# A state-space layer followed by gated sparse latent attention over 256 tokens

A Trainium2 kernel in Tile, and a series of changes to it. Each change is traced through the code, then its result is given.

The kernel works through a list of weight units. `Stream` loads each unit on `nc.sync` into one of four `raw` slots, splits it into high and low F32R parts, and calls the unit's `pe` function for the TensorE matmuls into PSUM. Most other work, such as convolutions, norms, gates and attention heads, sits in generators that `run` advances by one yield per unit, in the order of `self.active` and then of `self.behind`. The three 32 KiB tags of `big` are reused from phase to phase, while `d2` holds the working tiles of the heads. Tile derives the waits between conflicting accesses from the order in which the code writes them, and hands out tile slots at first writes.

## The inputs

The reference program's inputs, by name, type and shape:

~~~text
x: float32 [1, 256, 2048]
ssd_w_in: float32 [1, 2048, 10304]
ssd_conv_w: float32 [1, 4, 6144]
ssd_conv_b: float32 [1, 6144]
ssd_dt_bias: float32 [1, 64]
ssd_a_log: float32 [1, 64]
ssd_d_skip: float32 [1, 64]
ssd_norm_g: float32 [1, 4096]
ssd_w_out: float32 [1, 4096, 2048]
dsa_w_in: float32 [1, 2048, 4944]
dsa_q_norm_g: float32 [1, 512]
dsa_kv_norm_g: float32 [1, 256]
dsa_w_uq: float32 [1, 512, 4096]
dsa_w_uk: float32 [1, 32, 256, 128]
dsa_w_uv: float32 [1, 32, 256, 128]
dsa_w_idx_q: float32 [1, 512, 1024]
dsa_w_out: float32 [1, 4096, 2048]
ln_g: float32 [2, 2048]
ln_b: float32 [2, 2048]
~~~

## The kernel

This version passes the check below. Parts that the changes do not touch are left out, as marked.

~~~python
import math
from contextlib import ExitStack
import concourse.bass as bass
import concourse.tile as tile
from concourse import mybir
from concourse.masks import make_identity
from concourse._compat import with_exitstack
F32 = mybir.dt.float32
F32R = mybir.dt.float32r
I32 = mybir.dt.int32
AF = mybir.ActivationFunctionType
ALU = mybir.AluOpType
PSUM = bass.MemoryType.PSUM
P = 128
T = 256
D = 2048
KT = D // P
NG = 8
NH1 = 64
NH2 = 32
NIX = 16
ALPHA = 4.0 ** 0.25
LN_EPS = 1e-5
RMS_EPS = 1e-6
ATT_SCALE = 128.0 ** -0.5
BIG = 1.5e38
GONE = -3.4e38
MAGIC = 1597463007.0
# ... lines 29 to 31 left out
PC_CONV = 0
PC_NORM = 240
PC_SKIP = 272
PC_LNG = 304
PC_LNB = 320
PC_QG = 336
PC_KVG = 340
PC_N = 342
RAW = 4
SPLIT = 4
DT_AT = 4
ON_ACT = 1
EARLY = 8
HELD = 6
LAST = 8
AHEAD = 2
MOVING, STILL, KEYS, TWO = range(4)
class Unit:
    def __init__(self, src, width, pe, use):
        self.src, self.width, self.pe, self.use = src, width, pe, use
class Stream:
    def __init__(self, nc, wraw, whi, wlo):
        self.nc, self.wraw, self.whi, self.wlo = nc, wraw, whi, wlo
        self.units, self.starts, self.active, self.behind = [], {}, [], []
        self.raws, self.parts, self.halfway = {}, {}, {}
        self.pos = self.ready = 0
        self.limit = 1 << 30
        self.homes = {}
        self.wide = 0
        self.extra = {}
    def add(self, src, width, pe, use):
        self.units.append(Unit(src, width, pe, use))
        return len(self.units) - 1
    def side(self, i, gen, behind=False):
        self.starts.setdefault(i, []).append((behind, gen))
    def load(self, i):
        if i < len(self.units):
            u = self.units[i]
            r = self.wraw.tile([P, 1024], F32, tag="raw", name=f"raw{i}")
            dst = r[:, :u.width]
            if len(u.src.shape) == 3:
                dst = dst.rearrange("p (b c) -> p b c", b=u.src.shape[1])
            self.nc.sync.dma_start(dst, u.src)
            self.raws[i] = r
    def convert_halves(self, i):
        r = self.raws.pop(i)
        h, l = self.parts[i] = self.places(i)
        for k in range(2):
            c = slice(k * 512, (k + 1) * 512)
            self.nc.scalar.activation(h[:, c], r[:, c], AF.Copy)
            self.nc.vector.tensor_sub(l[:, c], r[:, c], h[:, c].bitcast(F32))
        self.ready += 1
# ... lines 84 to 96 left out
    def places(self, i):
        u = self.units[i]
        if i in self.homes:
            pool, o = self.homes[i]
            t = [pool.tile([P, 1088], F32R, tag=k, name=f"{k}{i}") for k in ("hi", "lo")]
        else:
            o = 16 if u.use == STILL else 0
            t = [pool.tile([P, 1088], F32R, tag=k, name=f"{k}{i}")
                 for pool, k in ((self.whi, "hi"), (self.wlo, "lo"))]
        if u.use == KEYS:
            return [a[:, 32:1056].rearrange("p (a b) -> p a b", a=2) for a in t]
        if u.use == TWO:
            return [a[:, o + 16:o + 720].rearrange("p (a b) -> p a b", a=2)[:, :, 0:336] for a in t]
        return [a[:, o:o + u.width] for a in t]
    def finish(self, i, eng):
        if i in self.halfway:
            eng.tensor_sub(*self.halfway.pop(i))
        self.load(i + RAW)
    def start(self, i):
        assert i == self.ready
        self.convert(i, None, later=True)
        self.ready += 1
    def convert_to(self, end, eng=None):
        while self.ready < min(end, self.limit):
            self.convert(self.ready, eng or self.nc.vector)
            self.ready += 1
    def run(self, end):
        while self.pos < end:
            i = self.pos
            self.convert_to(i + SPLIT)
            self.wide = self.extra.get(i, self.wide)
            self.units[i].pe(*self.parts.pop(i))
            for behind, (fn, *a) in self.starts.pop(i, []):
                (self.behind if behind else self.active).append(fn(*a))
            self.active = [g for g in self.active if next(g, self) is not self]
            self.behind = [g for g in self.behind if next(g, self) is not self]
            self.pos += 1
    def drain(self):
        for g in self.active + self.behind:
            for _ in g:
                pass
        self.active, self.behind = [], []
@with_exitstack
def trunk_kernel(ctx: ExitStack, tc: tile.TileContext, x, xt, w1, wdt, dtp, prm, wo1,
# ... lines 141 to 143 left out
    cpool = ctx.enter_context(tc.tile_pool(name="cpool", bufs=1))
    big = ctx.enter_context(tc.tile_pool(name="big", bufs=1))
    wraw = ctx.enter_context(tc.tile_pool(name="wraw", bufs=RAW))
    whi = ctx.enter_context(tc.tile_pool(name="whi", bufs=SPLIT))
    wlo = ctx.enter_context(tc.tile_pool(name="wlo", bufs=SPLIT))
    dram = ctx.enter_context(tc.tile_pool(name="dram", bufs=1, space=bass.MemoryType.DRAM))
    p_acc = ctx.enter_context(tc.tile_pool(name="p_acc", bufs=3, space=PSUM))
    p_y = ctx.enter_context(tc.tile_pool(name="p_y", bufs=2, space=PSUM))
    p_m = ctx.enter_context(tc.tile_pool(name="p_m", bufs=2, space=PSUM))
    p_s = ctx.enter_context(tc.tile_pool(name="p_s", bufs=1, space=PSUM))
    st = Stream(nc, wraw, whi, wlo)
    v = nc.vector
    def acc_tile(name):
        return p_acc.tile([P, 512], F32, tag="acc", name=name)
    def y_tile(name):
        return p_y.tile([P, 512], F32, tag="y", name=name)
    def m_tile(name):
        return p_m.tile([P, 512], F32, tag="m", name=name)
    def s_tile(name):
        return p_s.tile([P, 512], F32, tag="s", name=name)
    xT = big.tile([P, KT, 2 * T], F32R, tag="A", name="xT")
    scr = big.tile([P, 8192], F32, tag="C", name="scr")
    xr = scr[:, 0:4096].rearrange("p (k t) -> p k t", k=KT)
    w_dt = scr[:, 4096:5120].rearrange("p (k c) -> p k c", k=KT)
    par = cpool.tile([P, PC_N], F32, tag="par", name="par")
    convh = par[:, PC_CONV:PC_CONV + 240]
    dtb = cpool.tile([P, 2], F32, tag="dtb", name="dtb")
    ident = cpool.tile([P, P], F32, tag="ident", name="ident")
    make_identity(nc, ident)
    cmask = cpool.tile([P, 384], F32, tag="cmask", name="cmask")
# ... lines 174 to 177 left out
    yg = [big.tile([P, KT, 2 * T], F32R, tag="B", name="yg0"), None]
    def rsqrt(pool, dst, val, n, w, tag):
        t = pool.tile([n, w], F32, tag=tag, name=tag)
        v.tensor_scalar(dst.bitcast(I32), val.bitcast(I32), -0.5, MAGIC, op0=ALU.mult,
                        op1=ALU.add)
        for k in range(3):
            v.tensor_mul(t, dst, dst)
            v.scalar_tensor_tensor(t, t, -0.5, val, op0=ALU.mult, op1=ALU.mult)
            v.scalar_tensor_tensor(dst, t, 1.5, dst, op0=ALU.add, op1=ALU.mult)
    def rsqrt1_steps(dst, val, t):
        v.tensor_scalar(dst.bitcast(I32), val.bitcast(I32), -0.5, MAGIC1, op0=ALU.mult,
                        op1=ALU.add)
# ... lines 190 to 199 left out
    def now(gen):
        for _ in gen:
            pass
    ssd = ExitStack()
    sp1 = ssd.enter_context(tc.tile_pool(name="sp1", bufs=1))
    sp2 = ssd.enter_context(tc.tile_pool(name="sp2", bufs=2))
    sp3 = ssd.enter_context(tc.tile_pool(name="sp3", bufs=3))
    selr = sp1.tile([P, 2, P], F32R, tag="selr", name="selr")
# ... lines 208 to 213 left out
    acs_d = dram.tile([NH1, T], F32, tag="acs_d", name="acs_d")
    dtk = sp1.tile([P, 2, NH1], F32, tag="dtk", name="dtk")
    ask = sp1.tile([P, 2, NH1], F32, tag="ask", name="ask")
    p_dt = y_tile("p_dt")
    def small(k, n=P):
        return scr[:, 5120 + P * k:5120 + P * k + n]
    def dt_steps():
# ... lines 221 to 261 left out
        yg[1] = big.tile([P, KT, 2 * T], F32R, tag="C", name="yg1")
        yield
    def stream_w(half, cell, name):
        def pe(h, l):
            if half == 0:
                cell["ps"] = acc_tile(name)
            ps, xs = cell["ps"], cell["x"][0]
            first, second = (1, 0) if half else (0, 1)
            n, st.wide = T + st.wide, 0
            for lo in (first, second):
                for k in range(8):
                    kt = half * 8 + k
                    last = half == 1 and lo == second and k == 7
                    wt = (l if lo else h)[:, k * P:(k + 1) * P]
                    for c in (range(1) if lo else range(2)):
                        nc.tensor.matmul(ps[:, 0:n], wt, xs[:, kt, c * T:c * T + n],
                                         start=(kt == 0 and not lo and c == 0),
                                         stop=last and c == (1 - lo), skip_group_check=True)
                        n = T
        return pe
    def times_x(cell, ks, w, c, kt, first=False, last=False):
        for j, k in enumerate(ks):
            n, st.wide = T + st.wide, 0
            nc.tensor.matmul(cell["ps"][:, 0:n], w[:, k * P:(k + 1) * P],
                             xcell[0][:, kt + j, c * T:c * T + n], start=first and j == 0,
                             stop=last and j == len(ks) - 1, skip_group_check=True)
    def stream_both(q):
        def pe(h, l):
            for b, cell in enumerate(two):
                if q == 0:
                    cell["ps"] = acc_tile(f"acc_two{b}")
                ks = range(4 * b, 4 * b + 4)
                times_x(cell, ks, h, 0, 4 * q, first=q == 0)
                times_x(cell, ks, h, 1, 4 * q)
                times_x(cell, ks, l, 0, 4 * q)
        return pe
# ... lines 298 to 315 left out
    G = [dict() for _ in range(NG)]
    MS = {}
    def conv_steps(g, kind, ci, cc, cell):
        ps = cell["ps"][:, 0:T]
        acc = sp3.tile([P, T], F32, tag="cacc", name=f"ca{cc}")
        def w(k):
            return convh[:, cc * 5 + k:cc * 5 + k + 1]
# ... lines 323 to 329 left out
        if kind == "x":
            dst = sp2.tile([P, T], F32, tag="xs", name=f"xs{g}_{ci}", bufs=12)
        else:
            dst = sp1.tile([P, T], F32, tag=kind, name=f"{kind}{g}")
# ... lines 334 to 338 left out
    def z_steps(g, ci, cell):
        ps = cell["ps"][:, 0:T]
        zs = sp2.tile([P, T], F32, tag="zs", name=f"zs{g}_{ci}", bufs=4)
        nc.scalar.activation(zs, ps, AF.Tanh, scale=0.5)
        yield
        v.scalar_tensor_tensor(zs, zs, 1.0, ps, op0=ALU.add, op1=ALU.mult)
        G[g][("z", ci)] = zs
        yield
    def cb_steps(g):
# ... lines 348 to 352 left out
        cm = sp2.tile([P, 384], F32, tag="cbm", name=f"cbm{g}")
# ... lines 354 to 356 left out
    def abc_steps(g, c):
        h = g * 8 + 2 * c
        a = sp3.tile([P, 2, T], F32, tag="abc", name=f"abc{h}")
        nc.gpsimd.dma_start(a, acs_d[h:h + 2, :].rearrange("(o h) t -> o h t", o=1)
                            .broadcast_to([P, 2, T]))
        G[g][("abc", c)] = a
        yield
    def m_steps(g, c):
        a = G[g].pop(("abc", c))
        es = []
        for k in range(2):
            hh = g * 8 + 2 * c + k
            e = sp3.tile([P, 384], F32, tag="E", name=f"E{hh}")
            for s, o in ((0, 0), (1, 256)):
# ... lines 371 to 373 left out
                else:
                    v.tensor_scalar(dst, src, ask[:, s, hh:hh + 1], 0.0,
                                    op0=ALU.subtract, op1=ALU.min)
            es.append(e)
        yield
        for k, e in enumerate(es):
            nc.scalar.activation(e, e, AF.Exp, scale=-1.0 if k < ON_ACT else 1.0)
        yield
        ms = []
        for k, e in enumerate(es):
            hh = g * 8 + 2 * c + k
            m = sp2.tile([P, 384], F32, tag="M", name=f"M{hh}", bufs=4)
            v.tensor_mul(m, e, G[g]["cbm"])
            ms.append(m)
        G[g][("M", c)] = ms
        yield
    def xst_steps(g, half):
        xsT = sp2.tile([P, 2, 2, P], F32, tag="xsT", name=f"xsT{g}_{half}")
        st.wide = 96 if g == half == 0 else 0
        pm = m_tile(f"pxs{g}_{half}")
        for c in (0, 1):
            for s in (0, 1):
                o = (2 * s + c) * P
                nc.tensor.transpose(pm[:, o:o + P],
                                    G[g][("x", 2 * half + c)][:, s * P:(s + 1) * P], ident)
        yield
        h0 = g * 8 + 4 * half
        v.tensor_mul(xsT.rearrange("p s c (k q) -> p s (c k) q", k=2),
                     pm.rearrange("p (s h q) -> p s h q", s=2, h=4),
                     dtk[:, :, h0:h0 + 4].unsqueeze(3).broadcast_to([P, 2, 4, 64]))
        G[g][("xsT", half)] = xsT
        yield
    def y_steps(g, half):
        st.wide = 96
        py = y_tile(f"y{g}_{half}")
        xsT = G[g][("xsT", half)]
        ms = [G[g].pop(("M", 2 * half + c)) for c in (0, 1)]
        for c in (0, 1):
            for s in (0, 1):
                ws = slice(s * 256, 256 + s * 128)
                for k in (0, 1):
                    ks = slice(64 * k, 64 * k + 64)
                    nc.tensor.matmul(py[ks, c * T + s * P:(c + 1) * T], xsT[:, s, c, ks],
                                     ms[c][k][:, ws], start=(c == 0 and s == 0),
                                     stop=(s == 1), skip_group_check=True)
        yield
        vts = [G[g][("x", 2 * half + c)] for c in (0, 1)]
        for c, vt in enumerate(vts):
            j = PC_SKIP + g * 4 + 2 * half + c
            v.scalar_tensor_tensor(vt, vt, par[:, j:j + 1], py[:, c * T:(c + 1) * T],
                                   op0=ALU.mult, op1=ALU.add)
            v.tensor_mul(vt, vt, G[g].pop(("z", 2 * half + c)))
        yield
        sqs = [sp2.tile([P, T], F32, tag="sq", name=f"sq{g}_{2 * half + c}", bufs=3)
               for c in (0, 1)]
        for vt, sq in zip(vts, sqs):
            nc.scalar.activation(sq, vt, AF.Square)
        yield
        if half == 0:
            nc.gpsimd.tensor_add(sqs[1], sqs[1], sqs[0])
            G[g]["sq"] = sqs[1]
            return
        for sq in sqs:
            nc.gpsimd.tensor_add(sq, sq, G[g].pop("sq"))
            G[g]["sq"] = sq
        yield
        if g < NG - 2:
            two = [sp1.tile([P, T], F32R, tag=f"sq{t}", name=f"sq{t}{g}") for t in "hl"]
            nc.scalar.activation(two[0], sq, AF.Copy)
            nc.gpsimd.tensor_sub(two[1], sq, two[0].bitcast(F32))
        yield
        b, k = divmod(g, 2)
        if k == 0:
            MS[b] = s_tile(f"ms{b}")
        if g < NG - 2:
            for t in two:
                nc.tensor.matmul(MS[b][:, 0:T], selr[:, k, :], t, start=(k == 0 and t is two[0]),
                                 stop=(k == 1 and t is two[1]))
        else:
            nc.tensor.matmul(MS[b][:, 0:T], sel[:, k, :], sq, start=(k == 0), stop=(k == 1))
            st.wide = 96 if k == 0 else 0
        yield
    def norm_steps(b):
        ms = sp1.tile([2, T], F32, tag="ms", name=f"msv{b}")
        nc.scalar.activation(ms, MS[b][0:2, 0:T], AF.Copy)
        md, rd = (dram.tile([2, T], F32, tag=t, name=f"{t}{b}") for t in ("ms_d", "rs_d"))
        nc.gpsimd.dma_start(md, ms)
        col = sp1.tile([P, 4], F32, tag="col", name=f"col{b}")
        rcl = sp1.tile([P, 4], F32, tag="rcl", name=f"rcl{b}")
        nc.gpsimd.dma_start(col, md.rearrange("g (q j) -> (g q) j", j=4))
        yield
        yield
        yield
        v.tensor_scalar_add(col, col, 4.0 * RMS_EPS)
        rsqrt(sp1, rcl, col, P, 4, "rq")
        nc.gpsimd.dma_start(rd.rearrange("g (q j) -> (g q) j", j=4), rcl)
        rb = sp1.tile([P, 2, T], F32, tag="rb", name=f"rbs{b}")
        nc.gpsimd.dma_start(rb, rd.rearrange("(o g) t -> o g t", o=1).broadcast_to([P, 2, T]))
        yield
        yield
        yield
        fts = {}
        for c in range(10):
# ... lines 477 to 483 left out
            if c < 8:
                g, cc = 2 * b + c // 4, 8 * b + c
                ft = fts[c] = sp3.tile([P, T], F32, tag="yf", name=f"yf{cc}")
# ... lines 487 to 516 left out
    def out_proj(arr, act, name, evac, lead, tail, hold):
# ... lines 518 to 531 left out
        def unit(n, kb):
# ... lines 533 to 544 left out
            if kb == 15 and n < 3:
                for half in range(2):
                    st.side(i, (evac, n, half, cells[n]))
        for n in (0, 1):
            for kb in range(lead):
# ... lines 550 to 556 left out
    L = {}
    def residual(n, half, cell):
        cs = slice(n * 512, (n + 1) * 512)
        rr = L["r"][:, half, cs]
        v.scalar_tensor_tensor(rr, L["x"][:, half, cs], ALPHA, cell["ps"][half],
                               op0=ALU.mult, op1=ALU.add)
        for k in range(2):
            v.bn_stats(L["st"][:, half, 2 * n + k, :], rr[:, k * T:(k + 1) * T])
        yield
    out_proj(wo1, yg, "o1_", residual, 12, lambda *a: L["tail1"](*a), HELD)
    n_o1 = len(st.units)
    st.limit = n_o1 + AHEAD
    st.side(DT_AT, (dt_steps,))
    behind_turns = []
    for g in range(NG):
        u = 20 * g
        gap = 5 if g < 7 else 2
        st.side(u + 13, (cb_steps, g))
        st.side(u + 13, (xst_steps, g, 0))
        st.side(u + 18 + (g == NG - 1), (xst_steps, g, 1))
        for c in range(4):
            st.side(max(u + 5 + gap * c, 9 + c), (abc_steps, g, c))
            st.side(u + 13 + gap * c, (m_steps, g, c))
            if c % 2:
                behind_turns.append((u + 18 + max(gap * c, 2 * c), (y_steps, g, c // 2)))
        if g % 2:
            st.side(u + 18 + gap * 3 + 7, (norm_steps, g // 2), behind=g < NG - 1)
    for i, gen in behind_turns:
        st.side(i, gen)
    def load_x(a, b):
        nc.sync.dma_start(xr[:, a:b, :], xt[:, a:b, :])
    def split_x(a, b):
        nc.scalar.activation(xT[:, a:b, 0:T], xr[:, a:b, :], AF.Copy)
        v.tensor_sub(xT[:, a:b, T:2 * T], xr[:, a:b, :], xT[:, a:b, 0:T].bitcast(F32))
    def times_dt(a, b):
        for kt in range(a, b):
            for h in range(2):
                nc.tensor.matmul(p_dt[h * NH1:(h + 1) * NH1, 0:P], w_dt[:, kt, :],
                                 xr[:, kt, h * P:(h + 1) * P], start=(kt == 0),
                                 stop=(kt == KT - 1), skip_group_check=True)
    zero = scr[:, 7168:7425]
    v.memset(zero, 0.0)
    nc.scalar.activation(zero[:, 256:257], zero[:, 256:257], AF.Copy)
    def zeros(n):
        for _ in range(n):
            nc.tensor.matmul(p_y0[:, 0:256], zero[:, 0:P], zero[:, 0:256], start=True, stop=True)
    p_y0 = y_tile("zeros")
    zeros(6)
    for i in range(4):
        load_x(4 * i, 4 * i + 4)
        if i < 3:
            st.load(i)
    nc.sync.dma_start(w_dt, wdt)
    st.load(3)
    nc.sync.dma_start(par, prm)
    for h in (0, NH1):
        nc.sync.dma_start(dtb[h:h + NH1, :], dtp)
    split_x(0, 2)
    split_x(2, 4)
# ... lines 616 to 626 left out
    v.tensor_scalar_mul(convh, convh, 0.5)
    st.run(3)
    times_dt(0, 16)
    st.wide = 16
    st.run(n_ssd + 27)
    ssd.close()
    st.wide = 64
    d1 = ctx.enter_context(tc.tile_pool(name="d1", bufs=1))
    between = ExitStack()
    wmore = between.enter_context(tc.tile_pool(name="wmore", bufs=6))
    for i in (-2, -1, 0, 1, 2, 3, 8, 9):
        st.homes[n_o1 + i] = wmore, 56
    rx = big.tile([P, 4, D], F32, tag="A", name="rx")
    L["r"], L["x"] = rx[:, 0:2, :], rx[:, 2:4, :]
    x1f = [rx[:, 2 + k, 0:512].rearrange("p (j t) -> p j t", j=4) for k in range(2)]
    L["st"] = d1.tile([P, 2, 8, 6], F32, tag="st", name="st1")
# ... lines 643 to 645 left out
    x1_d = dram.tile([P, 2, D], F32, tag="x1_d", name="x1_d")
    def ln_stats(half):
        mv, rs, ve, t = (d1.tile([P, k], F32, tag=f"{t}{half}", name=f"{t}{half}")
                         for t, k in (("mv", 2), ("rs", 1), ("ve", 1), ("t", 1)))
        v.bn_aggr(mv, L["st"][:, half].rearrange("p a b -> p (a b)"))
        v.tensor_scalar_add(ve, mv[:, 1:2], LN_EPS)
        return mv, rs, rsqrt1_steps(rs, ve, t)
    X1 = []
    def stream_tok(kb, width, cell, name, held=None):
        def mm(kb, h, l, half):
            ps = cell["ps"][half][:, 0:width]
# ... lines 657 to 665 left out
        def pe(h, l):
# ... lines 667 to 669 left out
            if held is None:
                mm(kb, h, l, 1)
                return
            held.append((kb, h, l))
            L["early"](kb)
            if len(held) == EARLY:
# ... lines 676 to 678 left out
                st.convert_to(n_o1 + EARLY + 4)
        return pe
    GT = {}
    def gate_steps(h, cell):
        ps, d2 = cell["ps"][:, 0:T], L["d2"]
        if h < 16:
            g = A["gates"][h]
        else:
            g = d2.tile([P, T], F32, tag="gate", name=f"gate{h}", bufs=7)
        nc.scalar.activation(g, ps, AF.Tanh, scale=0.5)
        yield
        v.scalar_tensor_tensor(g, g, 1.0, ps, op0=ALU.add, op1=ALU.mult)
        GT[h] = g
        yield
    def add_gate(h):
        cell = {"x": xcell}
        for half in range(2):
            i = st.add(wg[h * 2 + half], 1024, stream_w(half, cell, f"g{h}"), STILL)
        st.side(i, (gate_steps, h, cell))
    A = {}
    def lat_norm(cell, width, g0, nt, name, dst):
        bs = d1.tile([P, 2, 6], F32, tag=name + "b", name=name + "b")
        mv = d1.tile([P, 2, 2], F32, tag=name + "m", name=name + "m")
        ss = d1.tile([P, 2], F32, tag=name + "s", name=name + "s")
        rs = d1.tile([P, 2], F32, tag=name + "r", name=name + "r")
        ps, tok = cell["ps"], A[name]
        for half in range(2):
            nc.scalar.activation(tok[:, half, :], ps[half][:, 0:tok.shape[2]], AF.Copy)
            v.bn_stats(bs[:, half], ps[half][:, 0:width])
        yield
        for half in range(2):
            v.bn_aggr(mv[:, half, :], bs[:, half])
        v.tensor_mul(ss, mv[:, :, 0], mv[:, :, 0])
        v.scalar_tensor_tensor(ss, ss, RMS_EPS, mv[:, :, 1], op0=ALU.add, op1=ALU.add)
        rsqrt(d1, rs, ss, P, 2, "sq")
        for half in range(2):
            v.tensor_scalar_mul(tok[:, half, 0:width], tok[:, half, 0:width], rs[:, half:half + 1])
        yield
        yield
        for q in range(nt // 2):
            st.wide = 64
            pm = m_tile(f"{name}t{q}")
            for k in range(2):
                for half in range(2):
                    o = k * T + half * P
                    c = (2 * q + k) * P
                    nc.tensor.transpose(pm[:, o:o + P], tok[:, half, c:c + P], ident)
            yield
            for k in range(2):
                kt = 2 * q + k
                gs = par[:, g0 + kt:g0 + kt + 1]
                hi, lo = A[dst][:, kt, 0:T], A[dst][:, kt, T:2 * T]
                nc.scalar.activation(hi, pm[:, k * T:(k + 1) * T], AF.Copy, scale=gs)
                v.scalar_tensor_tensor(lo, pm[:, k * T:(k + 1) * T], gs, hi.bitcast(F32),
                                       op0=ALU.mult, op1=ALU.subtract)
            yield
    def kidx_steps(cell):
        yield
        tok, kd = A["kv"], A["kd"]
        v.tensor_scalar_mul(A["wi"], tok[:, :, 320:336], 0.25 * 0.125)
        for k in range(2):
            v.tensor_copy(kd[:, :, k * 64:(k + 1) * 64], tok[:, :, 256:320])
        yield
        yield
        st.wide = 64
        pm = m_tile("kdt")
        for half in range(2):
            nc.tensor.transpose(pm[:, half * P:(half + 1) * P], kd[:, half, :], ident)
        yield
        v.tensor_copy(A["kp"], pm[:, 0:T])
        yield
    cells = {"kv": {}, "q": {}}
    held = []
    for kb in range(8):
        i = st.add(wcq[kb], 1024, stream_tok(kb, 512, cells["q"], "qp",
                                             held if kb < EARLY else None), MOVING)
    st.side(i, (lat_norm, cells["q"], 512, PC_QG, 4, "q", "cqT"))
    for kb in range(8):
        i = st.add(wkv[kb], 672, stream_tok(kb, 336, cells["kv"], "kvp"), TWO)
    st.side(i, (lat_norm, cells["kv"], 256, PC_KVG, 2, "kv", "ckvT"))
    st.side(i, (kidx_steps, cells["kv"]))
    gates = iter(range(NH2))
    st.extra[len(st.units) + 1] = 96
    for _ in range(3):
        add_gate(next(gates))
    def idx_pe(q, cell):
        def pe(h, l):
            cell["ps"] = acc_tile(f"ix{q}")
            for k in range(2):
                ps = cell["ps"][:, k * T:(k + 1) * T]
                for kt in range(4):
                    o = (k * 4 + kt) * P
                    nc.tensor.matmul(ps, h[:, o:o + P], cqT[:, kt, 0:T], start=(kt == 0), stop=False)
                    nc.tensor.matmul(ps, h[:, o:o + P], cqT[:, kt, T:2 * T], start=False, stop=False)
                    nc.tensor.matmul(ps, l[:, o:o + P], cqT[:, kt, 0:T], start=False, stop=(kt == 3))
        return pe
    def idx_steps(q, cell):
        qx = A["qx"][:, q]
        nc.scalar.activation(qx.rearrange("p a b -> p (a b)"), cell["ps"], AF.Copy)
        yield
# ... lines 779 to 801 left out
    def top_steps():
        sc = A["sc"]
        for k in range(8):
            for j, (a, b) in enumerate(((0, 128), (128, 384))):
                m8 = d2.tile([P, 8], F32, tag=f"m8{j}", name=f"m8_{k}_{j}")
# ... lines 807 to 819 left out
    PR = {}
# ... lines 821 to 841 left out
    def pair_b(p):
        def pe(h, l):
# ... lines 844 to 851 left out
            PR[p]["pq"] = pq
        return pe
    def evac_steps(p, names):
        for nm in names:
            ps = PR[p]["p" + nm]
            if nm == "v":
                hi, lo = (d2.tile([P, T], F32R, tag=f"hv{k}", name=f"hv{p}_{k}", bufs=3)
                          for k in range(2))
                t = d2.tile([P, T], F32, tag="hv2", name=f"hv{p}_2", bufs=3)
                nc.scalar.activation(hi, ps[:, 0:T], AF.Copy)
                nc.scalar.activation(t, ps[:, T:2 * T], AF.Copy)
                v.tensor_sub(lo, ps[:, 0:T], hi.bitcast(F32))
                PR[p]["v"] = hi, lo, t
                continue
            pp = ps.rearrange("p (k t) -> p k t", k=2)
            w = T if nm == "k" else P
            if nm == "q" and p == 0:
                d2.tile([P, 16], F32, tag="gap2", name="gap2", bufs=1)
            hi, lo = (d2.tile([P, 2, w], F32R, tag=f"h{nm}{k}", name=f"h{nm}{p}_{k}") for k in range(2))
            t = d2.tile([P, 2, P], F32, tag=f"h{nm}2", name=f"h{nm}{p}_2")
            nc.scalar.activation(hi, pp[:, :, T - w:T], AF.Copy)
            v.tensor_sub(lo, pp[:, :, T - w:T], hi.bitcast(F32))
            nc.scalar.activation(t, pp[:, :, 0:P], AF.Copy)
            PR[p][nm] = hi, lo, t
        yield
    def head_steps(h):
        p, k = divmod(h, 2)
        (qh, ql, q1), (kh, kl, k1) = ([a[:, k, :] for a in PR[p][nm]] for nm in "qk")
        vh, vl, v2 = (a[:, k * P:(k + 1) * P] for a in PR[p]["v"])
        pl = y_tile(f"lg{h}")
        nc.tensor.matmul(pl[:, 128:384], qh, kh, start=True, stop=False)
        nc.tensor.matmul(pl[:, 128:384], qh, kl, start=False, stop=False)
# ... lines 884 to 886 left out
        lg = d2.tile([P, 384], F32, tag="lg", name=f"lgs{h}")
        mx = d2.tile([P, 2], F32, tag="mx", name=f"mx{h}")
        sm = d2.tile([P, 2], F32, tag="sm", name=f"sm{h}")
        rn = d2.tile([P, 2], F32, tag="rn", name=f"rn{h}")
        parts = ((0, 0, 128), (1, 128, 384))
        for j, a, b in parts:
            v.tensor_tensor_reduce(out=lg[:, a:b], in0=pl[:, a:b], in1=mb[:, a:b],
                                   scale=-ATT_SCALE, scalar=3.0e38, op0=ALU.add, op1=ALU.min,
                                   accum_out=mx[:, j:j + 1])
        yield
        for j, a, b in parts:
            nc.scalar.activation(lg[:, a:b], lg[:, a:b], AF.Exp, scale=-1.0,
                                 bias=mx[:, j:j + 1], accum_out=sm[:, j:j + 1])
        yield
        v.reciprocal(rn, sm)
        for j, a, b in parts:
            v.tensor_scalar(lg[:, a:b], lg[:, a:b], rn[:, j:j + 1], 0.5,
                            op0=ALU.mult, op1=ALU.mult)
        yield
        yield
        pt = m_tile(f"pt{h}")
        for a in (0, 128, 256):
            nc.tensor.transpose(pt[:, a:a + 128], lg[:, a:a + 128], ident)
        yield
        if h == 0:
            d2.tile([P, 48], F32, tag="gap3", name="gap3", bufs=1)
        ph, pl = (d2.tile([P, T], F32R, tag=f"prT{j}", name=f"prT{h}_{j}") for j in range(2))
        p2 = d2.tile([P, P], F32, tag="prT2", name=f"prT{h}_2")
        nc.scalar.activation(ph, pt[:, 0:T], AF.Copy)
        nc.scalar.activation(p2, pt[:, T:384], AF.Copy)
        v.tensor_sub(pl, pt[:, 0:T], ph.bitcast(F32))
        yield
        yield
        po = y_tile(f"o{h}")
        nc.tensor.matmul(po[:, 0:T], vh, ph, start=True, stop=False)
        nc.tensor.matmul(po[:, 0:T], vh, pl, start=False, stop=False)
        nc.tensor.matmul(po[:, 0:T], vl, ph, start=False, stop=False)
        nc.tensor.matmul(po[:, P:T], v2, p2, start=False, stop=True)
        yield
        og = d2.tile([P, T], F32, tag="og", name=f"og{h}")
        v.tensor_mul(og, po[:, 0:T], GT.pop(h))
        if h == 0:
            OG.append(big.tile([P, KT, 2 * T], F32R, tag="A", name="og0"))
        if h == 16:
            OG.append(big.tile([P, KT, 2 * T], F32R, tag="C", name="og1"))
        dst = OG[h // 16][:, h % 16, :]
        yield
        nc.scalar.activation(dst[:, 0:T], og, AF.Copy)
        yield
        v.tensor_sub(dst[:, T:2 * T], og, dst[:, 0:T].bitcast(F32))
        yield
    OG = []
    left = NH2 - 8
    for p in range(NH2 // 2):
        src = wab[2 * p]
        i = st.add(wab[2 * p], 1024, pair_a(p), KEYS)
        st.side(i, (evac_steps, p, ("k", "v")))
        i = st.add(wab[2 * p + 1], 1024, pair_b(p), STILL)
        st.side(i, (evac_steps, p, ("q",)))
        if p == 0:
            st.extra[i + 1] = 64
        st.side(i + 3, (head_steps, 2 * p))
        st.side(i + 5, (head_steps, 2 * p + 1))
        n = (left * (p + 1)) // 16 - (left * p) // 16
        for _ in range(n):
            add_gate(next(gates))
    n_heads = len(st.units)
    def residual2(n, half, cell):
        cs = slice(n * 512, (n + 1) * 512)
        rr = L["r"][:, half, cs]
        v.scalar_tensor_tensor(rr, rr, ALPHA, cell["ps"][half], op0=ALU.mult, op1=ALU.add)
        for k in range(2):
            v.bn_stats(L["st"][:, half, 2 * n + k, :], rr[:, k * T:(k + 1) * T])
        yield
    out_proj(wo2, OG, "o2_", residual2, 13, lambda *a: L["tail2"](*a), LAST)
    pts = {}
    def normed(half, between=()):
# ... lines 964 to 970 left out
        nm = d1.tile([P, 1], F32, tag=f"nm{half}", name=f"nm{half}")
# ... lines 972 to 980 left out
    def turn(half, q):
        pts[half, q] = pm = (m_tile, m_tile, s_tile, y_tile)[q](f"x1t{half}{q}")
        for j in range(4):
            kt = 4 * q + j
            nc.tensor.transpose(pm[:, j * P:(j + 1) * P], L["r"][:, half, kt * P:(kt + 1) * P],
                                ident)
# ... lines 987 to 1000 left out
    def tail1(cell, held, mm):
# ... lines 1002 to 1005 left out
        X1.append(big.tile([P, KT, 2 * T], F32R, tag="B", name="x1T"))
# ... lines 1007 to 1023 left out
        p2, p3 = put(0, 2), put(0, 3)
        def split():
            st.start(n_o1 + 6)
            st.start(n_o1 + 7)
            yield
            st.finish(n_o1 + 6, v)
# ... lines 1030 to 1044 left out
    L.update(tail1=tail1, early=early)
    st.run(n_o1)
    st.drain()
    sC = big.tile([P, 8192], F32, tag="C", name="sC")
    o = [0]
    def area(*shape):
        n = math.prod(shape)
        t = sC[:, o[0]:o[0] + n]
        o[0] += n
        if len(shape) == 2:
            t = t.rearrange("p (a b) -> p a b", a=shape[0])
        elif len(shape) == 3:
            t = t.rearrange("p (a b c) -> p a b c", a=shape[0], b=shape[1])
        return t
    A.update(kv=area(2, 336), q=area(2, 512), wi=area(2, NIX), kd=area(2, P),
             kp=area(T), qx=area(4, 2, T), ra=area(2, 768), sc=area(384),
             cb=area(384))
    free = area(6, T)
    A["gates"] = ([free[:, k, :] for k in range(6)] + [A["qx"][:, k // 2, k % 2, :] for k in range(8)]
                  + [A["q"][:, 0, k * T:(k + 1) * T] for k in range(2)])
    nc.gpsimd.memset(A["cb"], 0.0)
    for a, w, b in ((0, 128, 0), (128, 256, 128)):
        nc.gpsimd.affine_select(out=A["cb"][:, a:a + w], in_=A["cb"][:, a:a + w],
                                pattern=[[-1, w]], compare_op=ALU.is_ge, fill=-BIG, base=b,
                                channel_multiplier=1)
    nc.gpsimd.tensor_copy(A["sc"], A["cb"])
    st.run(n_o1 + EARLY)
    nc.gpsimd.dma_start(x1_d, L["r"])
    st.run(n_o1 + EARLY + 2)
    between.close()
    lat = ctx.enter_context(tc.tile_pool(name="lat", bufs=1))
    lat.tile([P, 56], F32, tag="gap0", name="gap0")
    cqT = lat.tile([P, 4, 2 * T], F32R, tag="cqT", name="cqT")
    lat.tile([P, 16], F32, tag="gap1", name="gap1")
    ckvT = lat.tile([P, 2, 2 * T], F32R, tag="ckvT", name="ckvT")
    A.update(ckvT=ckvT, cqT=cqT)
    mb = lat.tile([P, 384], F32, tag="mb", name="mb")
    heads = ExitStack()
    d2 = L["d2"] = heads.enter_context(tc.tile_pool(name="d2", bufs=2))
    def x1_steps():
        for n in range(4):
            cs = slice(n * 512, (n + 1) * 512)
            gb = [d2.tile([P, 512], F32, tag=t, name=f"gb{n}_{t}") for t in ("hk0", "hk1")]
            for k in range(2):
                nc.gpsimd.dma_start(gb[k], lnr[k:k + 1, cs].broadcast_to([P, 512]))
            yield
            for op, w in ((v.tensor_mul, gb[0]), (v.tensor_add, gb[1])):
                for half in range(2):
                    r = L["r"][:, half, cs]
                    yield
                    op(r, r, w)
    def last(cell, held, mm):
        r, sts = L["r"], L["st"]
        def mean(half):
            mv, rs, ve, t = (d1.tile([P, k], F32, tag=f"{a}{half}", name=f"{a}{half}")
                             for a, k in (("mv", 2), ("rs", 1), ("ve", 1), ("t", 1)))
            v.bn_aggr(mv, sts[:, half].rearrange("p a b -> p (a b)"))
            v.tensor_scalar_add(ve, mv[:, 1:2], LN_EPS)
            return mv, rs, rsqrt1_steps(rs, ve, t)
        def cut(half, n):
            cs = slice(n * 512, (n + 1) * 512)
            return r[:, half, cs], gbf[:, 0, cs], gbf[:, 1, cs]
        def center(half, n, mv):
            s, g, _ = cut(half, n)
            v.scalar_tensor_tensor(s, s, mv[:, 0:1], g, op0=ALU.subtract, op1=ALU.mult)
        def scale(half, n, rs):
            s, _, b = cut(half, n)
            v.scalar_tensor_tensor(s, s, rs, b, op0=ALU.mult, op1=ALU.add)
            cs = slice(n * 512, (n + 1) * 512)
            nc.sync.dma_start(out[half * P:(half + 1) * P, cs], s)
        def normed2(half):
            mv, rs, steps = mean(half)
            for n in range(4):
                next(steps, None)
                next(steps, None)
                center(half, n, mv)
            now(steps)
            for n in range(4):
                scale(half, n, rs)
        def normed2b():
            mv, rs, steps = mean(1)
            neg = cmask[:, P:2 * P]
            nc.scalar.activation(neg, nident, AF.Copy, scale=mv[:, 0:1])
            for n in range(3):
                for t in turned[n]:
                    nc.tensor.matmul(sums[n], turned[3], t, start=t is turned[n][0], stop=False)
            for t in c3a:
                nc.tensor.matmul(sums[3][:, 0:T], turned[3], t, start=t is c3a[0], stop=False,
                                 skip_group_check=True)
            nc.tensor.matmul(sums[3][:, T:2 * T], ident, c3b, start=False, stop=False,
                             skip_group_check=True)
            for n in range(4):
                nc.tensor.matmul(sums[n], neg, cut(1, n)[1], start=False, stop=True,
                                 skip_group_check=n == 3)
            now(steps)
            for n in range(4):
                s, _, b = cut(1, n)
                v.scalar_tensor_tensor(s, sums[n], rs, b, op0=ALU.mult, op1=ALU.add)
                nc.sync.dma_start(out[P:2 * P, n * 512:(n + 1) * 512], s)
        part = m_tile("part")
        k = len(held) - 4
        for a in held[:k]:
# ... lines 1147 to 1153 left out
        normed2(0)
        nident = cmask[:, 0:P]
        nc.scalar.activation(nident, ident, AF.Copy, scale=-1.0)
        v.scalar_tensor_tensor(c3, c3, ALPHA, cell["ps"][1], op0=ALU.mult, op1=ALU.add)
        v.bn_stats(sts[:, 1, 6, :], c3[:, 0:256])
        g3 = cut(1, 3)[1]
        c3a = [wturn.tile([P, T], F32R, tag=f"c3a{k}", name=f"c3a{k}") for k in "hl"]
        v.tensor_mul(c3[:, 0:T], c3[:, 0:T], g3[:, 0:T])
        nc.scalar.activation(c3a[0], c3[:, 0:T], AF.Copy)
        v.tensor_sub(c3a[1], c3[:, 0:T], c3a[0].bitcast(F32))
        sums = [acc_tile(f"c{n}") for n in range(3)] + [y_tile("c3")]
        v.tensor_add(c3[:, 256:512], c3[:, 256:512], part[:, 0:256])
        c3b = wturn.tile([P, T], F32, tag="c3b", name="c3b")
        nc.gpsimd.tensor_mul(c3b, c3[:, 256:512], g3[:, 256:512])
        v.bn_stats(sts[:, 1, 7, :], c3[:, 256:512])
        normed2b()
    L["tail2"] = last
    st.run(n_heads)
    fin = big.tile([P, 4, D], F32, tag="B", name="fin")
    L["r"], gbf = fin[:, 0:2, :], fin[:, 2:4, :]
    nc.gpsimd.dma_start(fin[:, 0:2, :], x1_d)
    st.side(n_heads + 7, (x1_steps,))
    nc.gpsimd.dma_start(gbf, lnr[2:4, :].rearrange("(o h) t -> o h t", o=1).broadcast_to([P, 2, D]))
    st.run(n_heads + 40)
    heads.close()
    wmore = ctx.enter_context(tc.tile_pool(name="wlast", bufs=4))
    for i in range(len(st.units) - 4, len(st.units)):
        st.homes[i] = wmore, 0
    wturn = ctx.enter_context(tc.tile_pool(name="wturn", bufs=1))
    turned = [[cqT[:, n, :], (cqT[:, 3, :], ckvT[:, 0, :], ckvT[:, 1, :])[n]]
              for n in range(3)] + [wturn.tile([P, P], F32R, tag="idr", name="idr")]
    def turned_steps():
        nc.scalar.activation(turned[3], ident, AF.Copy)
        for n in range(3):
            s, g = L["r"][:, 1, n * 512:(n + 1) * 512], gbf[:, 0, n * 512:(n + 1) * 512]
            v.tensor_mul(s, s, g)
            yield
            nc.scalar.activation(turned[n][0], s, AF.Copy)
            yield
            v.tensor_sub(turned[n][1], s, turned[n][0].bitcast(F32))
            yield
    st.side(len(st.units) - 14, (turned_steps,))
    st.run(len(st.units))
    st.drain()
def _arrays(i):
    import numpy as np
    def blocks(w, cols):
        k, n = w.shape
        w = w.reshape(k // 256, 2, P, n // cols, cols).transpose(3, 0, 2, 1, 4)
        return w.reshape(-1, P, 2 * cols)
    def columns(w):
        n = w.shape[1]
        return w.reshape(2, 8, P, n // P, P).transpose(3, 0, 2, 1, 4).reshape(-1, P, 1024)
    def chan(a):
        a = a.reshape((-1, P) + a.shape[1:])
        return np.swapaxes(a, 0, 1).reshape(P, -1)
# ... lines 1210 to 1222 left out
    def pairs(w, nk):
        return w.reshape(nk, P, 16, 256).transpose(2, 1, 0, 3)
# ... lines 1225 to 1244 left out
def kernel(**inputs):
# ... lines 1246 to 1252 left out
    for name, a in _arrays({k: _np.asarray(a) for k, a in inputs.items()}).items():
        a = _np.ascontiguousarray(a)
        arrays[f"in_{name}_dram"] = a
        args.append(nc.dram_tensor(f"in_{name}_dram", a.shape, _mybir.dt.from_np(a.dtype), kind="ExternalInput").ap())
    args.append(nc.dram_tensor("out_0_dram", (T, D), _mybir.dt.float32, kind="ExternalOutput").ap())
# ... lines 1258 to 1262 left out
~~~

## The check

Each version is built for the chip and then run in the instruction-level simulator with its race detector on. The run must end, and the outputs must be finite and agree with the reference within bounds. A version can fail by a data race (a PSUM bank conflict among them), a semaphore race, a deadlock, NaN or inf, wrong values, a read of memory that it has not written, or a refusal by the build. The simulator fills memory that was never written with NaN and refuses most reads of bytes that still belong to an earlier tile. Tile gives a tile its slot at its first write; tiles of one tag take their slots in the order in which the code first writes them, while other ready work may be reordered; a deadlock over slots is found when the kernel is built.

## Change 1, to the kernel above

~~~diff
--- before.py
+++ after.py
@@ -8,6 +8,7 @@
 F32 = mybir.dt.float32
 F32R = mybir.dt.float32r
 I32 = mybir.dt.int32
+U16 = mybir.dt.uint16
 AF = mybir.ActivationFunctionType
 ALU = mybir.AluOpType
 PSUM = bass.MemoryType.PSUM
@@ -902,18 +903,24 @@
         for j, a, b in parts:
             v.tensor_scalar(lg[:, a:b], lg[:, a:b], rn[:, j:j + 1], 0.5,
                             op0=ALU.mult, op1=ALU.mult)
-        yield
-        yield
-        pt = m_tile(f"pt{h}")
-        for a in (0, 128, 256):
-            nc.tensor.transpose(pt[:, a:a + 128], lg[:, a:a + 128], ident)
+        halves = cmask.bitcast(U16)
+        turned = d2.tile([P, 768], U16, tag="ptu", name=f"ptu{h}", bufs=1)
+        nc.gpsimd.tensor_copy(halves.rearrange("p (a t) -> p a t", a=2),
+                              lg.bitcast(U16).rearrange("p (t a) -> p a t", a=2))
+        nc.sync.dma_start_transpose(turned.rearrange("p (k t) -> p k t", k=6), halves)
+        yield
+        yield
+        pt = d2.tile([P, T], F32, tag="ptf", name=f"ptf{h}", bufs=1)
+        nc.gpsimd.tensor_copy(pt.bitcast(U16).rearrange("p (t a) -> p a t", a=2),
+                              turned.rearrange("p (a t) -> p a t", a=2)[:, :, 0:T])
         yield
         if h == 0:
             d2.tile([P, 48], F32, tag="gap3", name="gap3", bufs=1)
         ph, pl = (d2.tile([P, T], F32R, tag=f"prT{j}", name=f"prT{h}_{j}") for j in range(2))
-        p2 = d2.tile([P, P], F32, tag="prT2", name=f"prT{h}_2")
+        p2 = par[:, P * k:P * (k + 1)]
         nc.scalar.activation(ph, pt[:, 0:T], AF.Copy)
-        nc.scalar.activation(p2, pt[:, T:384], AF.Copy)
+        nc.scalar.activation(p2.bitcast(U16).rearrange("p (t a) -> p a t", a=2),
+                             turned.rearrange("p (a t) -> p a t", a=2)[:, :, T:384], AF.Copy)
         v.tensor_sub(pl, pt[:, 0:T], ph.bitcast(F32))
         yield
         yield
@@ -923,7 +930,7 @@
         nc.tensor.matmul(po[:, 0:T], vl, ph, start=False, stop=False)
         nc.tensor.matmul(po[:, P:T], v2, p2, start=False, stop=True)
         yield
-        og = d2.tile([P, T], F32, tag="og", name=f"og{h}")
+        og = d2.tile([P, T], F32, tag="og", name=f"og{h}", bufs=1)
         v.tensor_mul(og, po[:, 0:T], GT.pop(h))
         if h == 0:
             OG.append(big.tile([P, KT, 2 * T], F32R, tag="A", name="og0"))
~~~

The PE transpose of lg is replaced by a 16-bit DMA transpose through cmask and ptu, with p2 placed in par and og cut to one slot. Two things are to be checked: whether the overwritten parts of cmask and par hold nothing that is read later, and whether the single ptu slot can be freed by p2's copy when the next head is to write it.

`halves` covers all 384 F32 columns of `cmask`, and `p2` covers `par[:, 0:256]`. `convh` fills columns 0 to 239; PC_NORM = 240 begins below 256, and no printed line reads it. The state-space generators, `conv_steps` and `norm_steps` among them, end with `st.run(n_o1)` and `st.drain()`. `lat_norm` reads `par` from PC_QG = 336 and PC_KVG = 340; PC_SKIP, PC_LNG and PC_LNB start at 272, 304 and 320. `last` fills `nident` and `neg` in `cmask` before reading them, and the attention bias has its own `A["cb"]`. As far as the printed lines show, the overwritten words are dead. The 16-bit copies stay below 2^24, so they are exact.

Let a head issue its transpose at unit X. Its `pt` copy falls at X+2 and its `p2` copy at X+3. Heads start two or four units apart, so the next transpose can ask for `ptu` at X+2. The `p2` copy needs only the finished `turned` and par columns whose last matmul, two heads back, is written by X+1. Weights that ScalarE converts up to X+3 were requested by X-1 through `self.load(i + RAW)`. Nothing it needs stands behind the waiting DMA, so the slot comes free. The single `ptf` slot is read at X+3 and rewritten at X+4 at the earliest. `og` is written at X+6 and last read at X+8, and the next head, later in `self.active`, writes it at X+8 or later.

Verdict: it passes the check.

Result: the version passed the check.

## Change 2, to the kernel above

~~~diff
--- before.py
+++ after.py
@@ -8,6 +8,7 @@
 F32 = mybir.dt.float32
 F32R = mybir.dt.float32r
 I32 = mybir.dt.int32
+U16 = mybir.dt.uint16
 AF = mybir.ActivationFunctionType
 ALU = mybir.AluOpType
 PSUM = bass.MemoryType.PSUM
@@ -911,7 +912,7 @@
         if h == 0:
             d2.tile([P, 48], F32, tag="gap3", name="gap3", bufs=1)
         ph, pl = (d2.tile([P, T], F32R, tag=f"prT{j}", name=f"prT{h}_{j}") for j in range(2))
-        p2 = d2.tile([P, P], F32, tag="prT2", name=f"prT{h}_2")
+        p2 = par[:, P * k:P * (k + 1)]
         nc.scalar.activation(ph, pt[:, 0:T], AF.Copy)
         nc.scalar.activation(p2, pt[:, T:384], AF.Copy)
         v.tensor_sub(pl, pt[:, 0:T], ph.bitcast(F32))
@@ -923,7 +924,7 @@
         nc.tensor.matmul(po[:, 0:T], vl, ph, start=False, stop=False)
         nc.tensor.matmul(po[:, P:T], v2, p2, start=False, stop=True)
         yield
-        og = d2.tile([P, T], F32, tag="og", name=f"og{h}")
+        og = d2.tile([P, T], F32, tag="og", name=f"og{h}", bufs=1)
         v.tensor_mul(og, po[:, 0:T], GT.pop(h))
         if h == 0:
             OG.append(big.tile([P, KT, 2 * T], F32R, tag="A", name="og0"))
~~~

The third probability tile p2 moves from d2 into alternating 128-column parts of par, og gets a single slot, and a U16 name is added. Two things are to be checked: whether nothing reads the former contents of par[:, 0:256] once heads write there, and whether each og is last read before the next head's og must take the one slot.

`p2` occupies columns 0:128 of `par` for even heads and 128:256 for odd ones. `convh` lay in columns 0 to 239 and the field at PC_NORM = 240 begins below 256. The users of `convh` are the setup code and state-space generators; no printed line reads PC_NORM, whose name points to `norm_steps`, one of those generators. They are all finished by `st.run(n_o1)` and `st.drain()` before any head is written. `lat_norm` reads from 336 and 340, and PC_SKIP, PC_LNG and PC_LNB begin at 272, 304 and 320. Head h+2 starts four or more units after head h and writes `p2` five printed yields on, at offset 9 or later; head h's `po` matmul reads it at offset 7. Tile's dependency makes the copy wait for that matmul.

Head h writes `og` at offset 8, copies it on ScalarE at 9 and reads it last in `v.tensor_sub(dst[:, T:2 * T], og, dst[:, 0:T].bitcast(F32))` at 10. The next head starts two or four units later, so its `v.tensor_mul` falls at 10 or 12. At a tie the earlier head comes first in `self.active`, so the release is written before the request. `U16` is only an alias.

Verdict: it passes the check.

Result: the version passed the check.

## Change 3, to the kernel above

~~~diff
--- before.py
+++ after.py
@@ -916,14 +916,15 @@
         nc.scalar.activation(p2, pt[:, T:384], AF.Copy)
         v.tensor_sub(pl, pt[:, 0:T], ph.bitcast(F32))
         yield
-        yield
-        po = y_tile(f"o{h}")
+        if k:
+            yield
+        po = m_tile(f"o{h}")
         nc.tensor.matmul(po[:, 0:T], vh, ph, start=True, stop=False)
         nc.tensor.matmul(po[:, 0:T], vh, pl, start=False, stop=False)
         nc.tensor.matmul(po[:, 0:T], vl, ph, start=False, stop=False)
         nc.tensor.matmul(po[:, P:T], v2, p2, start=False, stop=True)
         yield
-        og = d2.tile([P, T], F32, tag="og", name=f"og{h}")
+        og = d2.tile([P, T], F32, tag="og", name=f"og{h}", bufs=1)
         v.tensor_mul(og, po[:, 0:T], GT.pop(h))
         if h == 0:
             OG.append(big.tile([P, KT, 2 * T], F32R, tag="A", name="og0"))
~~~

The output product po moves from y_tile to m_tile, even heads skip one yield before it, and og gets a single slot. Two things are to be checked: whether the one og slot can be released by an odd head's last read when the following even head is to write it, and whether two p_m slots serve pt and po of overlapping heads without a cycle.

Count units from the first `wab` unit; `run` gives each generator one yield per unit. Pair 0 spans four units, so head 1 starts at 6 and head 2 at 8. The printed yields put head 1's `v.tensor_mul(og, po[:, 0:T], GT.pop(h))` at 14, its ScalarE copy at 15 and its `v.tensor_sub(dst[:, T:2 * T], og, dst[:, 0:T].bitcast(F32))` at 16. `if k:` spares head 2 one yield, so its `v.tensor_mul` falls at 15. Steps common to both heads shift both alike. The one `og` slot is requested before its last reader is written.

The Trainium skill's PSUM page calls VectorE's queue strict FIFO. Head 2's multiply waits for the slot of head 1's `og`; that slot waits for head 1's subtraction; the subtraction stands behind the multiply. The circle is closed.

In `p_m`, head 2's `po` keeps one slot because that multiply is its reader. Head 3's `pt` keeps the other, since `v.tensor_sub(pl, pt[:, 0:T], ph.bitcast(F32))` is also queued behind. Head 3's `po` finds both taken, and the build deadlocks.

Verdict: it deadlocks.

Result: the version deadlocked.

~~~text
DeadlockException: Deadlock detected!
Tile fin_13115 (needed by I-13116, InstDMACopy from kernel.py::1175) is waiting for a slot of tag 'B' of pool 'big' (bufs=1); all of that tag's slots are held by x1T_7941.
Tile og2_10004 (needed by I-10005, InstTensorTensor from kernel.py::928) is waiting for a slot of tag 'og' of pool 'd2' (bufs=1); all of that tag's slots are held by og1_9949.
Tile raw284_10023 (needed by I-10024, InstDMACopy from kernel.py::74) is waiting for a slot of tag 'raw' of pool 'wraw' (bufs=4); all of that tag's slots are held by raw280_9821, raw281_9860, raw282_9922, raw283_9976.
Tile o3_10093 (needed by I-10094, InstMatmult from kernel.py::922) is waiting for a slot of tag 'm' of pool 'p_m' (bufs=2); all of that tag's slots are held by o2_9951, pt3_9956.
[cut]
~~~

## Change 4, to the kernel above

~~~diff
--- before.py
+++ after.py
@@ -1168,11 +1168,11 @@
         v.bn_stats(sts[:, 1, 7, :], c3[:, 256:512])
         normed2b()
     L["tail2"] = last
-    st.run(n_heads)
+    st.run(n_heads + 6)
     fin = big.tile([P, 4, D], F32, tag="B", name="fin")
     L["r"], gbf = fin[:, 0:2, :], fin[:, 2:4, :]
     nc.gpsimd.dma_start(fin[:, 0:2, :], x1_d)
-    st.side(n_heads + 7, (x1_steps,))
+    st.side(n_heads + 13, (x1_steps,))
     nc.gpsimd.dma_start(gbf, lnr[2:4, :].rearrange("(o h) t -> o h t", o=1).broadcast_to([P, 2, D]))
     st.run(n_heads + 40)
     heads.close()
~~~

The allocation and loading of fin and gbf, and the start of x1_steps, are moved six units later into the second output projection. Two things are to be checked: whether x1_steps finishes each column block of L["r"] before residual2 reads it and before heads.close(), and whether no unit traced before n_heads + 6 needs fin or gbf.

`x1_steps` yields five times per column block, so with its start at n_heads + 13 the four blocks end at n_heads + 18, 23, 28 and 33. `out_proj` begins with `for n in (0, 1):` over `range(lead)`, 26 units with lead 13, and attaches `residual2` only at `kb == 15`. For n = 0 and 1 that is no earlier than n_heads + 26, after 18 and 23. Block 2 needs sixteen more units past those 26, so n_heads + 41 or later, after 28. `n < 3` leaves block 3 to `last`. `st.run(n_heads + 40)` executes unit n_heads + 39, past 33, so the `gb` tiles are done before `heads.close()`.

Units n_heads to n_heads + 5 are among the first `lead` units and multiply `OG` by `wo2`. `L["r"]` is looked up when a generator executes: `x1_steps` looks it up first at n_heads + 14 and computes on it from n_heads + 15. `gbf` is read by `turned_steps`, started fourteen units before the end, and by `last`. Both DMA loads are written before unit n_heads + 6, so every reader follows its writer and Tile makes it wait.

Verdict: it passes the check.

Result: the version passed the check.
